# A change to a kernel

A Trainium2 kernel in raw Bass. Each change is traced through the code before it is run; then its result is given, and at the end why.

## The inputs

From the reference program:

~~~python
D_MODEL = 1024
BATCH = 1
SEQ = 256
DEPTH = 2
GRID_W = 64
CTX_LEN = 256
RMS_EPS = 1e-6
ROPE_BASE = 10000.0
FNET_GROUPS = 4
FNET_GROUP_DIM = 64
FNET_WIDTH = FNET_GROUPS * FNET_GROUP_DIM
NA_HEADS = 12
NA_HEAD_DIM = 64
NA_WIDTH = NA_HEADS * NA_HEAD_DIM
NA_KH = 8
NA_KW = 16
NA_KEYW = 2 * NA_KW
NA_NCB = GRID_W // NA_KW
AB_IN = FNET_WIDTH + 3 * NA_WIDTH
AB_OUT = FNET_WIDTH + NA_WIDTH
RET_HEADS = 4
RET_DK = D_MODEL // RET_HEADS
RET_DV = 2 * RET_DK
RET_QK = RET_HEADS * RET_DK
RET_V = RET_HEADS * RET_DV
RET_IN = 2 * RET_QK + 2 * RET_V
RET_CHUNK = 128
N_EXPERTS = 16
N_GROUPS = 4
EXPERTS_PER_GROUP = N_EXPERTS // N_GROUPS
TOP_K = 2
D_EXPERT = D_MODEL // 2
DEPTH_2 = 1
EPS = 1e-6
ATTN_GROUPS = ((128, 1), (512, 4), (2048, 16))
N_GROUPS_2 = 3
HEADS_PER_GROUP = 8
HEAD_DIM = 64
ATTN_WIDTH = HEADS_PER_GROUP * HEAD_DIM
N_ATTN_HEADS = N_GROUPS_2 * HEADS_PER_GROUP
ATTN_QKV_COLS = N_GROUPS_2 * 3 * ATTN_WIDTH
NUM_BUCKETS = 32
REL_MAX_DISTANCE = 1024
def setup_inputs(seed=0):
    out = dict(first_inputs(seed))
    for name, value in second_inputs(seed + 1).items():
        if name != "x":
            out[name + "_2"] = value
    return out
def setup_inputs(seed=0):
    import zlib
    import numpy as np
    out = dict(_drawn_inputs(seed))
    spreads = {}
    factors = {'na_rpb': 8.0,
     'norm_w_2': 3.946,
     'q_norm_w_2': 8.0,
     'k_norm_w_2': 8.0,
     'rel_bias_2': 3.478,
     'lb_fwd_2': 3.077,
     'lb_bwd_2': 3.207,
     'hg_norm_w_2': 8.0}
    for name, (base, spread) in spreads.items():
        noise = np.random.default_rng([zlib.crc32(name.encode()), seed]).standard_normal(out[name].shape)
        drawn = base * np.exp(spread * noise) if base else spread * noise
        out[name] = jnp.asarray(drawn.astype(out[name].dtype))
    for name, factor in factors.items():
        out[name] = (out[name] * factor).astype(out[name].dtype)
    return out
~~~

## The kernel

This version passes the check below. Parts that the changes do not touch are left out, as marked.

~~~python
from contextlib import ExitStack
import numpy as np
import concourse.bass as bass
from concourse import mybir
F32 = mybir.dt.float32
BF16 = mybir.dt.bfloat16
F32R = mybir.dt.float32r
I32 = mybir.dt.int32
U32 = mybir.dt.uint32
ALU = mybir.AluOpType
ACT = mybir.ActivationFunctionType
AX = mybir.AxisListType
P = 128
D = 1024
KT = D // P
# ... lines 16 to 30 left out
EXPERTS = 16
# ... lines 32 to 64 left out
    at, out = 0, {}
# ... lines 66 to 69 left out
CST, CST_N = columns(("ident", P), ("ones", P), ("ones64", P), ("flip", P), ("flip64", P), ("tri", P), ("iota", P), ("tie", 16), ("tok", 8), ("row1", 16), ("fold", 16))
# ... lines 71 to 83 left out
def constants():
    f = np.float32
    i128 = np.arange(P)
    cst = np.zeros((P, CST_N), f)
# ... lines 88 to 95 left out
    cst[:, CST["tok"]] = np.stack([np.tile(i128[:, None], (1, 4)), np.tile(np.arange(4)[None], (P, 1))], -1).reshape(P, 8)
# ... lines 97 to 132 left out
    for g, (window, dil) in enumerate(GROUPS):
# ... lines 134 to 138 left out
    return dict(cst=cst, ca=ca, cb=cb, cc=cc, sel=sel.reshape(EXPERTS, EXPERTS * P))
def build(nc, w_all, h0, smalls, rpb, cst_d, ca_d, cb_d, cc_d, sel_d, toep_d, xtok_d, y_d, out_d):
    ctx = ExitStack()
    with ctx:
        def sb(name, cols):
            return ctx.enter_context(nc.sbuf_tensor(name, [P, cols], F32))
        def sem(name):
            return ctx.enter_context(nc.semaphore(name))
        ps = ctx.enter_context(nc.psum_tensor("ps", [P, 8, 512], F32))
        with nc.sbuf_tensor("ring", [P, SLOTS * BLK], F32) as ring:
            pass
        ring_r = ctx.enter_context(nc.sbuf_tensor("ring_r", [P, SLOTS * BLK], F32R))
        with nc.sbuf_tensor("hT", [P, KT * T], F32) as hT_:
# ... lines 152 to 154 left out
        with nc.sbuf_tensor("XT", [P, KT * T], F32) as XT_:
            pass
        XT = XT_[:, :].rearrange("p (k t) -> p k t", k=KT)
        XT_lo = ctx.enter_context(nc.sbuf_tensor("XT_lo", [P, KT * T], F32R))[:, :].rearrange("p (k t) -> p k t", k=KT)
        cst = sb("cst", CST_N)
# ... lines 160 to 169 left out
        with nc.sbuf_tensor("arena", [P, 30400], F32) as arena:
            pass
        with nc.sbuf_tensor("arena_r", [P, 30400], F32R) as arena_r:
            pass
        with nc.sbuf_tensor("below_lo", [P, 6144], F32), nc.sbuf_tensor("last_lo", [P, 4096], F32R) as last_lo:
            pass
        with nc.sbuf_tensor("reto_xs", [P, 4096], F32R) as reto_xs, nc.sbuf_tensor("below_g", [P, 10240], F32), \
                nc.sbuf_tensor("reto_los", [P, 4096], F32R) as reto_los:
# ... lines 178 to 184 left out
        def area(at, cols):
            assert at + cols <= 30400
            return arena[:, at:at + cols]
# ... lines 188 to 190 left out
        ident = cst[:, CST["ident"]]
        ones = cst[:, CST["ones"]]
        ones64 = cst[:, CST["ones64"]]
        flip, flip64 = cst[:, CST["flip"]], cst[:, CST["flip64"]]
# ... lines 195 to 217 left out
        gated = area(13312, 1024).rearrange("p (b t) -> p b t", b=2)
        hid = area(16384, 2048).rearrange("p (m t) -> p m t", m=4)
        sel = area(18432, 2048).rearrange("p (e m) -> p e m", e=EXPERTS)
# ... lines 221 to 226 stand in the diff
        ey = area(12288, 2048).rearrange("p (b c) -> p b c", b=2)
        ehT_hi, ehT_lo = (area_r(at, 512).rearrange("p (k s) -> p k s", k=4) for at in (0, 512))
        cg = area(0, 8192).rearrange("p (w t c) -> p w t c", w=2, t=4)
# ... lines 230 to 276 left out
        probs2 = [[area(at, 768) for at in pair] for pair in ((26112, 29184), (27648, 28416), (12288, 13056))]
# ... lines 278 to 283 left out
        tok_row = ctx.enter_context(nc.sbuf_tensor("tok_row", [P, 8], I32))
# ... lines 285 to 308 left out
        xt_mm, xt_ev, x_st, sel_rdy, pos_mm, full_rdy, slots_rdy, ix_mm, ix_rdy = map(sem, (
            "xt_mm", "xt_ev", "x_st", "sel_rdy", "pos_mm", "full_rdy", "slots_rdy", "ix_mm", "ix_rdy"))
        f_x, f_xa, f_xd, f_u1, f_u3, f_s, f_h, f_ht, f_he, f_d, f_ya, f_hh, f_cmb, f_cT = map(sem, (
            "f_x", "f_xa", "f_xd", "f_u1", "f_u3", "f_s", "f_h", "f_ht", "f_he", "f_d", "f_ya", "f_hh", "f_cmb", "f_cT"))
        f_c = sem("f_c")
        hi_rdy, lo_rdy, split_used, mr_mm, mr_ev, mt_mm, mt_ev = map(sem, (
            "hi_rdy", "lo_rdy", "split_used", "mr_mm", "mr_ev", "mt_mm", "mt_ev"))
        xg_ld, y_st = ([[sem(f"{n}{i}{j}") for j in range(2)] for i in range(2)] for n in ("xg_ld", "y_st"))
        c_ld = [sem(f"c_ld{i}") for i in range(3)]
# ... lines 318 to 336 left out
        NORM_COLS = [(0, T), (0, T), (0, T), (SEQ, T), (SEQ, T)]
        ROUTER_K = [(0, 2, 4, 6, 1, 3, 5, 7), range(KT)]
        def squares_of(i):
            if i == 1:
# ... lines 341 to 348 stand in the diff
        def na_q(seg, q):
            return slice(seg * SEQ + q * P, seg * SEQ + (q + 1) * P)
        def half(h):
            return slice(HD * (h % 2), HD * (h % 2) + HD)
# ... lines 353 to 474 left out
        def split_signal(n, q):
            return (lo_rdy if q < 3 else w_free[n % SLOTS]), 1
        block = ctx.enter_context(nc.Block())
        @block.sync
        def _(sp):
# ... lines 480 to 482 left out
            sp.dma_start(cst[:, :], cst_d).then_inc(ld_cst, 16)
            for j in range(SLOTS):
                sp.dma_start(slot(j), w_all[j]).then_inc(w_full[j], 16)
            holds = {B_MOE0 + 1: (x_st, 64), B_ADA3 + 2: (y_st[0][1], 128), B_RET: (f_cmb, 3), B_IB + 1: (y_st[1][1], 128), B_Z1: (f_cmb, 6)}
# ... lines 487 to 504 left out
        @block.gpsimd
        def _(pool):
            def gather(layer):
# ... lines 508 to 514 stand in the diff
                        pool.wait_ge(f_x, EXPERTS * layer + e - 1)
                    pool.indirect_dma_start(xg[:, e % 2], None, xtok_d, bass.IndirectOffsetOnAxis(
                        ap=slot_tok[:, e:e + 1].bitcast(U32), axis=0)).then_inc(xg_ld[layer][e % 2], 16)
                for j in range(2):
                    pool.wait_ge(y_st[layer][j], 128)
                for t, (landed, _) in enumerate(tile_ld(layer)):
                    for w in range(2):
                        pool.indirect_dma_start(cg[:, w, t], None, y_d, bass.IndirectOffsetOnAxis(
                            ap=tok_row[:, 4 * w + t:4 * w + t + 1].bitcast(U32), axis=0)).then_inc(landed, 16)
# ... lines 524 to 538 left out
            for i, (hp, q) in enumerate(AT_PAIRS):
# ... lines 540 to 546 left out
        def _(pe):
            def arrive(n):
                pe.wait_ge(w_full[n % SLOTS], 16 * (n // SLOTS + 1))
            def chain(out, pairs):
                for i, (a, b) in enumerate(pairs):
                    last = nc.tensor.matmul(out, a, b, start=(i == 0), stop=(i == len(pairs) - 1))
                return last
# ... lines 554 to 556 left out
            def warm(bank, n):
                some = cst[:, 0:256].bitcast(BF16)
                for _ in range(n):
                    nc.tensor.matmul(ps[:, bank, :], some[:, 0:P], some, start=True, stop=True)
# ... lines 561 to 571 left out
            def mod_cols_of(a, bank, after=1):
# ... lines 573 to 576 left out
                for c in range(4):
                    last = nc.tensor.matmul(ps[:, bank, at + 2 * c:at + 2 * c + 2], rows_of(a)[:, c // 2, c % 2 * P:(c % 2 + 1) * P],
                                            cst[:, CST["fold"]][:, 0:2], start=True, stop=True)
# ... lines 580 to 582 left out
            def three_terms(out, a_hi, a_lo, b_hi, b_lo, first, final):
                for i, (a, b) in enumerate(((a_hi, b_hi), (a_lo, b_hi), (a_hi, b_lo))):
                    last = nc.tensor.matmul(out, a, b, start=(first and i == 0), stop=(final and i == 2))
                return last
            def norm_sum(i, k, first=0, weight=ones, bank=7):
                a, b = NORM_COLS[i]
                pe.wait_ge(nm_sq, KT * i + k + 1)
                last = nc.tensor.matmul(ps[:, bank, 0:b - a], weight, squares_of(i)[:, k], start=(k == first), stop=(k == KT - 1))
                if k == KT - 1:
                    last.then_inc(nm_ms, 1)
            def norm_after(layer, k):
                if layer == 0:
                    norm_sum(2, k)
                else:
                    norm_sum(4, k, weight=sum_w[:, k:k + 1].broadcast_to([P, P]))
# ... lines 598 to 612 left out
            def router(layer):
# ... lines 614 to 617 left out
                for i, k in enumerate(ROUTER_K[layer]):
# ... lines 619 to 632 left out
                for tt in tts:
                    last = nc.tensor.matmul(ps[:, 6, tt * 16:tt * 16 + 16], rt_cols[:, tt * P:(tt + 1) * P],
                                            cst[:, CST["fold"]], start=True, stop=True)
# ... lines 636 to 646 left out
                nt = len(tts)
                chosen = rt[:, 704:704 + 16 * nt]
                nc.tensor.matmul(ps[:, 5, 0:16 * nt], cst[:, CST["tri"]], chosen, start=True, stop=False, skip_group_check=True)
                for j in range(1, nt):
                    nc.tensor.matmul(ps[:, 5, 16 * j:16 * nt], ones, chosen[:, 0:16 * (nt - j)], start=False, stop=(j == nt - 1),
                                     skip_group_check=True)
                chain(ps[:, 5, 64:80], [(ones, chosen[:, 16 * j:16 * j + 16]) for j in tts]).then_inc(pos_mm, 1)
# ... lines 654 to 673 left out
            def routed(layer):
                for s_, n in ((up1, 64), (up3, 64), (hid_rdy, 2), (dn_free, 2), (dn_mm, 128), (gT_mm, 1), (gb_mm, 16)):
                    pe.sem_inc(s_, n)
# ... lines 677 to 688 stand in the diff
                        pe.wait_ge(lo_rdy, e * 9 + (9 * c + 3 * n + q + 1))
                    else:
                        pe.wait_ge(w_free[(base + n) % SLOTS], e + ((base + n) // SLOTS + 1))
                def quarter(e, j, n, q, to, ks, cols, first, final, done=None):
                    quarter_wait(e, n, q)
                    for i, k in enumerate(ks):
                        for m, (x, w) in enumerate(((x_hi, w_hi), (x_lo, w_hi), (x_hi, w_lo))):
# ... lines 696 to 706 stand in the diff
                    last.then_inc(f_x, 1)
                def turn_hidden(j, c2):
                    for k in (2 * c2, 2 * c2 + 1):
                        last = nc.tensor.transpose(ps[:, 4, k * P:(k + 1) * P], eh[:, j, k * P:(k + 1) * P], ident)
                    last.then_inc(f_ht, 1)
                def turn(e, j, first, last_e, half_e):
                    some = not (first and j == 0)
                    pe.wait_ge(f_xa, e + (c + 1))
                    pe.wait_ge(f_xd, e + (c + 1))
# ... lines 716 to 721 left out
                    for q in range(4):
# ... lines 723 to 725 left out
                        if q == 2:
                            pe.wait_ge(f_h, e * 2 + (2 * c + 1))
                            if some:
# ... lines 729 to 735 stand in the diff
                    if some:
                        pe.wait_ge(f_ya, e + c)
                    for k in range(4):
# ... lines 739 to 744 left out
                                               k == 0, k == 3)
                            if k == 3:
                                last.then_inc(f_d, 1)
# ... lines 748 to 755 stand in the diff
                with pe.Fori(1, EXPERTS // 2 - 1) as i:
                    for j in range(2):
                        turn(i * 2 + j, j, False, False, i)
# ... lines 759 to 763 left out
                else:
                    pe.wait_ge(f_ya, 2 * EXPERTS)
                    warm(3, 40)
                for m in range(KT):
                    if m >= 2:
                        pe.wait_ge(f_cT, (KT - 1) * layer + m - 1)
                    for t in range(nt):
# ... lines 771 to 780 left out
                else:
                    warm(3, 16)
            def dense(layer):
                for s_, n in ((f_x, 16), (f_u1, 16), (f_u3, 32), (f_ht, 32), (f_d, 32), (ix_mm, 2), (f_c, 8),
# ... lines 785 to 795 left out
            def experts(layer):
# ... lines 797 to 809 left out
                with pe.Fori(0, EXPERTS) as e:
                    for m in range(4):
                        pe.wait_ge(hid_rdy, e * 4 + (u0 + m + 1))
                        for j, wj, done in ((0, w1, up1), (1, w3, up3)):
                            if m == 0:
                                arrive_e(e, base + j)
                            chain(ps[:, 2 * (m % 2) + j, 0:n],
# ... lines 817 to 821 left out
                    for m in range(8):
                        pe.wait_ge(dn_free, e * 8 + (d0 + m + 1))
                        chain(ps[:, 4 + m % 2, 0:n],
# ... lines 825 to 835 left out
            warm(3, 6)
# ... lines 837 to 854 left out
            for b in range(1, 5):
# ... lines 856 to 863 left out
                if b >= 3:
                    each, first = (4, 14) if b == 3 else (2, 16)
# ... lines 866 to 1000 left out
            for h in range(RET_H):
# ... lines 1002 to 1014 left out
                chain(ps[:, 4, 0:SEQ], [(ones, sqR[:, m]) for m in range(4)]).then_inc(rn_mm, 1)
# ... lines 1016 to 1076 left out
            def gla_scores(h):
                if h >= 2:
                    pe.wait_ge(pt_rdy, h - 1)
                A, B = h % 2, 2 + h % 2
                def part(c, n, at, width, keys, queries, bank=A):
# ... lines 1082 to 1095 left out
                for j in range(2):
                    for d in range(2):
                        pair = slice(64 * j, 64 * j + 64)
# ... lines 1099 to 1251 left out
        def _(act):
# ... lines 1253 to 1274 left out
            def norm_hi(i, k, seg, n, to, both=False):
                act.wait_ge(mod_ready, i + 2)
                act.wait_ge(nm_tmp, NORM_AT[i] + n + 1)
                part = XT[:, k, seg * SEQ:(seg + 1) * SEQ]
                for dst in (to[:, k], part)[:2 if both else 1]:
                    last = nc.scalar.activation(dst, part, ACT.Identity, scale=gains[:, i, k, seg:seg + 1],
                                                bias=modc[:, i // 2, 24 * (i % 2) + k, seg:seg + 1])
                last.then_inc(nm_x, 1)
            def norm_out(i):
                a, b = NORM_COLS[i]
                act.wait_ge(mod_ready, i + 2)
                for n, k in enumerate(ROUTER_K[i // 2]):
                    act.wait_ge(nm_tmp, NORM_AT[i] + n + 1)
                    for seg in range(1) if i == 1 and k % 2 else range(a // SEQ, 2):
                        part = XT[:, k, seg * SEQ:(seg + 1) * SEQ]
                        last = nc.scalar.activation(part, part, ACT.Identity, scale=gains[:, i, k, seg:seg + 1],
                                                    bias=modc[:, i // 2, 24 * (i % 2) + k, seg:seg + 1])
                    last.then_inc(nm_x, 1)
            def router(layer):
                nt = 4 if layer == 0 else 2
                table(ACT.Sigmoid)
                act.wait_ge(rt_mm, 2 * layer + 1)
                nc.scalar.activation(rt_cols[:, 0:nt * P], ps[:, 0, 0:nt * P], ACT.Copy).then_inc(rt_sig, 1)
                for tt in range(nt):
                    act.wait_ge(xt_mm, 4 * layer + tt + 1)
                    nc.scalar.activation(xtok[:, tt], ps[:, 1 + 2 * (tt % 2):3 + 2 * (tt % 2), :].rearrange("p b c -> p (b c)"),
                                         ACT.Copy).then_inc(xt_ev, 1)
                    if tt == 0:
                        act.wait_ge(rt_mm, 2 * layer + 2)
                        nc.scalar.activation(rt[:, 64:64 + 16 * nt], ps[:, 6, 0:16 * nt], ACT.Sigmoid).then_inc(rt_sig, 1)
                    act.wait_ge(xt_ev, 4 * layer + tt + 1)
                    act.dma_start(xtok_d[tt * P:(tt + 1) * P], xtok[:, tt]).then_inc(x_st, 16)
# ... lines 1307 to 1315 left out
            def routed(layer):
# ... lines 1317 to 1320 left out
                def copy_rows(e, j):
                    act.wait_ge(f_x, e + (c + 1))
                    nc.scalar.activation(x_hi[:, j], ps[:, 0:2, :].rearrange("p b (k s) -> p (b k) s", k=4), ACT.Copy).then_inc(f_xa, 1)
                def split(e, n, qs):
                    b = base + n
                    for q in qs:
                        if q == 0:
                            act.wait_ge(w_full[b % SLOTS], e * 16 + 16 * (b // SLOTS + 1))
                        if (n, q) == (1, 3):
                            act.wait_ge(f_u1, e + (c + 1))
                        elif n == 2 and q % 2:
                            act.wait_ge(f_u3, e * 2 + (2 * c + 1 + q // 2))
                        elif q < 3:
                            act.wait_ge(split_used, e * 8 + (8 * c + (1, 4, 7)[n] + (q // 2 if n == 2 else q)))
                        elif layer or not isinstance(e, int) or e:
                            act.wait_ge(f_d, e * 2 + 2 * c)
                        nc.scalar.activation(w_hi[:, q], slot(b, "p (q c) -> p q c", q=4)[:, q], ACT.Copy).then_inc(hi_rdy, 1)
# ... lines 1338 to 1340 left out
                                         ps[:, 4, c2 * 256:c2 * 256 + 256].rearrange("p (k s) -> p k s", k=2),
                                         ACT.Copy).then_inc(f_hh, 1)
                def turn(e, j, first, last_e, half_e):
                    split(e, 1, range(4))
# ... lines 1345 to 1350 stand in the diff
                    if not last_e:
                        copy_rows(e + 1, 1 - j)
                        split(e + 1, 0, range(4))
                    act.wait_ge(f_d, e * 2 + (2 * c + 2))
                    if not first:
                        act.wait_ge(y_st[layer][j], half_e * 16)
# ... lines 1357 to 1359 left out
                split(0, 0, range(4))
# ... lines 1361 to 1378 left out
            def dense(layer):
                for s_, n in ((f_xa, 16), (f_s, 16), (f_ya, 16), (f_hh, 32), (hi_rdy, 192), (y_st[layer][1], 128)):
                    act.sem_inc(s_, n)
                nt = 4 if layer == 0 else 2
                act.wait_ge(gT_mm, layer + 1)
                nc.scalar.activation(gateT[0:EXPERTS, 0:nt * P], ps[0:EXPERTS, 1, 0:nt * P], ACT.Copy).then_inc(gT_ev, 1)
                for e in range(EXPERTS):
                    act.wait_ge(gb_mm, EXPERTS * layer + e + 1)
                    nc.scalar.activation(Gt[:, e, 0:nt * P], ps[:, 2 + e % 4, 0:nt * P], ACT.Copy).then_inc(gb_ev, 1)
# ... lines 1388 to 1730 left out
        def _(dve):
            steps = [0]
            def link(ins):
                steps[0] += 1
                ins.then_inc(dve_step, 1)
                dve.wait_ge(dve_step, steps[0])
            def mods_out(a, bank, at=0):
                dve.wait_ge(mt_mm, 12 if a == 10 else a + 1)
                layer, m = a // 12, 4 * (MOD_ORDER[a] if a < 4 else a % 12)
                nc.vector.tensor_tensor(modc[:, layer, m:m + 4], ps[:, bank, at:at + 8].rearrange("p (m s) -> p m s", s=2),
                                        sm[:, SM["ada_b"]][:, 48 * layer + m:48 * layer + m + 4].unsqueeze(2).broadcast_to([P, 4, 2]),
                                        ALU.add).then_inc(mt_ev, 1)
                if a in (1, 3):
                    dve.wait_ge(mt_ev, a + 1)
                    half_k = slice(m - 8, m - 4)
                    nc.vector.scalar_tensor_tensor(
                        gains[:, 0, half_k], modc[:, 0, m:m + 4], 1.0,
                        sm[:, SM["norm_g"]][:, half_k].unsqueeze(2).broadcast_to([P, 4, 2]), ALU.add, ALU.mult
                    ).then_inc(mod_ready, 1)
                elif a % 6 == 3:
                    dve.wait_ge(mt_ev, a + 1)
                    n = a // 6
                    nc.vector.scalar_tensor_tensor(
                        gains[:, n], modc[:, layer, m - 4:m + 4], 1.0,
                        sm[:, SM["norm_g"]][:, KT * n:KT * (n + 1)].unsqueeze(2).broadcast_to([P, KT, 2]), ALU.add, ALU.mult
                    ).then_inc(mod_ready, 1)
            def norm(i):
# ... lines 1758 to 1765 left out
                for n, k in enumerate(ROUTER_K[i // 2] if i else range(KT)):
# ... lines 1767 to 1776 left out
            def z_split(*ps_):
                for p in ps_:
                    dve.wait_ge(dw_hi, DW_Z + p + 1)
                    nc.vector.tensor_tensor(z_part(p, ring_r), z_part(p, ring), as_f32(z_hi(p)), ALU.subtract).then_inc(dw_lo, 1)
# ... lines 1781 to 1793 left out
            def rank(src, out, q):
                bj = src.unsqueeze(2).broadcast_to([P, q, 4, 4])
                bi = src.unsqueeze(3).broadcast_to([P, q, 4, 4])
                gt = rt[:, 192:192 + 16 * q].rearrange("p (q i j) -> p q i j", q=q, i=4)
                eq = rt[:, 448:448 + 16 * q].rearrange("p (q i j) -> p q i j", q=q, i=4)
                tie = cst[:, CST["tie"]].unsqueeze(1).broadcast_to([P, q, 16])
                nc.vector.tensor_tensor(gt, bj, bi, ALU.is_gt)
                link(nc.vector.tensor_tensor(eq, bj, bi, ALU.is_equal))
# ... lines 1802 to 1804 left out
                link(nc.vector.tensor_reduce(out, eq, AX.X, ALU.add))
            def router(layer):
                nt = 4 if layer == 0 else 2
                q = 4 * nt
                scores = rt[:, 64:64 + 16 * nt]
                biased = rt[:, 128:128 + 16 * nt]
                rk = rt[:, 704:704 + 4 * q]
                gs, grk, den = rt[:, 768:768 + q], rt[:, 800:800 + q], rt[:, 832:832 + nt]
                val = rt[:, 896:896 + 4 * q]
                v3 = lambda x: x.rearrange("p (q j) -> p q j", j=4)
                dve.wait_ge(rt_sig, 2 * layer + 2)
                link(nc.vector.tensor_tensor(biased.rearrange("p (t e) -> p t e", t=nt), scores.rearrange("p (t e) -> p t e", t=nt),
                                             sm[:, SM["router_b"]].unsqueeze(1).broadcast_to([P, nt, 16]), ALU.add))
                rank(v3(biased), v3(rk), q)
                link(nc.vector.tensor_scalar(rk, rk, 1.5, None, ALU.is_lt))
                link(nc.vector.tensor_tensor(val, rk, biased, ALU.mult))
                link(nc.vector.tensor_reduce(gs, v3(val), AX.X, ALU.add))
                rank(v3(gs), v3(grk), nt)
                link(nc.vector.tensor_scalar(grk, grk, 0.5, None, ALU.is_lt))
                nc.vector.tensor_tensor(v3(rk), v3(rk), grk.unsqueeze(2).broadcast_to([P, q, 4]), ALU.mult).then_inc(sel_rdy, 1)
                dve.wait_ge(sel_rdy, layer + 1)
                link(nc.vector.tensor_tensor(val, rk, scores, ALU.mult))
                link(nc.vector.tensor_reduce(den, val.rearrange("p (t e) -> p t e", t=nt), AX.X, ALU.add))
                link(nc.vector.reciprocal(den, den))
                nc.vector.tensor_tensor(rt[:, 0:16 * nt].rearrange("p (t e) -> p t e", t=nt), val.rearrange("p (t e) -> p t e", t=nt),
                                        den.unsqueeze(2).broadcast_to([P, nt, 16]), ALU.mult).then_inc(gate_ready, 1)
                dve.wait_ge(pos_mm, layer + 1)
                link(nc.vector.tensor_reduce(rt2[:, 448:449], ps[:, 5, 64:80], AX.X, ALU.max))
# ... lines 1833 to 1836 left out
            def routed(layer):
# ... lines 1838 to 1840 left out
                nt = 4 if layer == 0 else 2
                c = EXPERTS * layer
                te = lambda x: x.rearrange("p (t e) -> p t e", t=nt)
                n16 = 16 * nt
                chosen, gates = rt[:, 704:704 + n16], rt[:, 0:n16]
                at, val, top = rt2[:, 0:n16], rt2[:, 64:64 + n16], rt2[:, 128:128 + n16]
                tmp, tmp2 = rt2[:, 192:192 + n16], rt2[:, 256:256 + n16]
                rmax, rsum, gmax, gmin = (rt2[:, 320 + 8 * j:320 + 8 * j + nt] for j in range(4))
                link(nc.vector.scalar_tensor_tensor(at, ps[:, 5, 0:n16], 1.0, chosen, ALU.add, ALU.mult))
                link(nc.vector.tensor_scalar(at, at, -1.0, None, ALU.add))
                def hot(t, a, b):
                    shape = [P, b - a, P]
                    return nc.vector.tensor_tensor(slots[:, t, a:b], cst[:, CST["iota"]].unsqueeze(1).broadcast_to(shape),
                                                   at[:, 16 * t + a:16 * t + b].unsqueeze(2).broadcast_to(shape), ALU.is_equal)
# ... lines 1855 to 1884 stand in the diff
                    dve.wait_ge(f_xa, e + (c + 1))
                    nc.vector.tensor_tensor(x_lo[:, j], ps[:, 0:2, :].rearrange("p b (k s) -> p (b k) s", k=4),
                                            as_f32(x_hi[:, j]), ALU.subtract).then_inc(f_xd, 1)
                def split(e, n, qs):
                    for q in qs:
                        dve.wait_ge(hi_rdy, e * 12 + (q0 + 4 * n + q + 1))
                        nc.vector.tensor_tensor(w_lo[:, q], slot(base + n, "p (q c) -> p q c", q=4)[:, q], as_f32(w_hi[:, q]),
                                                ALU.subtract).then_inc(*split_signal(base + n, q))
# ... lines 1893 to 1897 left out
                    nc.vector.tensor_tensor(eh[:, j, cols], es[:, j, cols], ps[:, (1, 3)[c2], 0:256], ALU.mult).then_inc(f_h, 1)
                def hidden_lo(e, c2):
                    dve.wait_ge(f_hh, e * 2 + (2 * c + 1 + c2))
                    nc.vector.tensor_tensor(ehT_lo[:, 2 * c2:2 * c2 + 2],
# ... lines 1902 to 1919 stand in the diff
                with dve.Fori(1, EXPERTS // 2 - 1) as i:
                    for j in range(2):
                        turn(i * 2 + j, j, False, False, i)
# ... lines 1923 to 1928 left out
                for t, (landed, before) in enumerate(tile_ld(layer)):
                    dve.wait_ge(landed, before + 32)
                    link(nc.vector.tensor_scalar(cg[:, 0, t], cg[:, 0, t], gmax[:, t:t + 1], None, ALU.mult))
                    nc.vector.scalar_tensor_tensor(cg[:, 0, t], cg[:, 1, t], gmin[:, t:t + 1], cg[:, 0, t], ALU.mult,
                                                   ALU.add).then_inc(f_cmb, 1)
                t0 = 0 if layer == 0 else SEQ
                for m in range(KT):
                    dve.wait_ge(f_c, KT * layer + m + 1)
                    for seg in range(t0 // SEQ, 2):
                        part = hT[:, m, seg * SEQ:(seg + 1) * SEQ]
                        last = nc.vector.scalar_tensor_tensor(part, ps[:, m % 2, seg * SEQ - t0:(seg + 1) * SEQ - t0],
                                                              modc[:, layer, 40 + m, seg:seg + 1], part, ALU.mult, ALU.add)
                    last.then_inc(f_cT if m < KT - 1 else res_done, 1)
                if layer == 0:
                    late_mods()
# ... lines 1944 to 1950 stand in the diff
                    mods_out(12, 7, 64)
                experts(layer)
                if layer == 0:
# ... lines 1954 to 1958 left out
            def experts(layer):
# ... lines 1960 to 1962 left out
                dve.wait_ge(x_st, 64 if layer == 0 else 96)
# ... lines 1964 to 1980 left out
                for m in range(KT):
                    for seg in range(t0 // SEQ, 2):
                        part = hT[:, m, seg * SEQ:(seg + 1) * SEQ]
                        last = nc.vector.scalar_tensor_tensor(part, acc[:, m, seg * SEQ - t0:(seg + 1) * SEQ - t0],
                                                              modc[:, layer, 40 + m, seg:seg + 1], part, ALU.mult, ALU.add)
# ... lines 1986 to 1999 left out
            nc.vector.tensor_copy(tok_bf[:, :], cst[:, CST["tok"]])
# ... lines 2001 to 2011 left out
            def mix_early(j):
                p, k = mix_half(j)
                dve.wait_ge(dw_hi, j + 1)
                nc.vector.tensor_tensor(mix_lo(p)[:, k], mix_part(p, ring)[:, k], as_f32(mix_hi(p)[:, k]),
                                        ALU.subtract).then_inc(dw_lo, 1)
            def mix_split(p):
                dve.wait_ge(dw_hi, DW_MIX + p + 1)
                nc.vector.tensor_tensor(mix_lo(p), mix_part(p, ring), as_f32(mix_hi(p)), ALU.subtract).then_inc(dw_lo, 1)
            for k in range(KT):
# ... lines 2021 to 2029 left out
                for seg in range(2):
                    part = XT[:, k, seg * SEQ:(seg + 1) * SEQ]
                    last = nc.vector.tensor_scalar(part, part, gains[:, 0, k, seg:seg + 1], modc[:, 0, k, seg:seg + 1],
# ... lines 2033 to 2036 left out
                nc.vector.tensor_tensor(XT_lo[:, k], XT[:, k], as_f32(mix_x[:, k]), ALU.subtract).then_inc(nm_lo, 1)
# ... lines 2038 to 2048 left out
            for q in range(2):
                b = bias_na[:, q].rearrange("p h (r c) -> p (h r) c", c=GRID_W)
                shape = [P, NA_H * ROWS, GRID_W]
                link(nc.vector.tensor_tensor(b, b, ca[:, CA["keep"]].unsqueeze(1).broadcast_to(shape), ALU.mult))
                bias_rdy = nc.vector.tensor_tensor(b, b, ca[:, CA["shut"]].unsqueeze(1).broadcast_to(shape), ALU.add)
# ... lines 2054 to 2058 left out
            def mixo_split(p):
                n = B_MIXO + p // 4
                dve.wait_ge(dw_hi, DW_MO + p + 1)
                nc.vector.tensor_tensor(part_of(n, p % 4, False, ring_r), part_of(n, p % 4, False, ring), as_f32(mo_w[p % 5]),
                                        ALU.subtract).then_inc(dw_lo, 1)
            def mixo_x(k):
                dve.wait_ge(xo_hi, k + 1)
                nc.vector.tensor_tensor(XT_lo[:, k], XT[:, k], as_f32(mo_x[:, k]), ALU.subtract).then_inc(nm_lo, 1)
# ... lines 2067 to 2091 left out
            for m in range(8):
# ... lines 2093 to 2096 left out
                for seg in range(2):
                    part = hT[:, m, seg * SEQ:(seg + 1) * SEQ]
# ... lines 2099 to 2104 left out
            def norm_lo(i, k, seg, n, hi, scaled=False):
                dve.wait_ge(nm_x, NORM_AT[i] + n + 1)
                part = XT[:, k, seg * SEQ:(seg + 1) * SEQ]
# ... lines 2108 to 2110 left out
                nc.vector.tensor_tensor(XT_lo[:, k, seg * SEQ:(seg + 1) * SEQ], part, as_f32(hi[:, k]), ALU.subtract).then_inc(nm_lo, 1)
            def ret_split(p):
                n = B_RET + p // 4
                dve.wait_ge(dw_hi, DW_RET + p + 1)
                nc.vector.tensor_tensor(part_of(n, p % 4, p // 4 in RET_V, ring_r), part_of(n, p % 4, p // 4 in RET_V, ring),
                                        as_f32(ret_hi(p)), ALU.subtract).then_inc(dw_lo, 1)
# ... lines 2117 to 2180 left out
            def reto_split(p):
                dve.wait_ge(dw_hi, DW_RETO + p + 1)
                nc.vector.tensor_tensor(reto_part(p, ring_r), reto_part(p, ring), as_f32(reto_hi(p)), ALU.subtract).then_inc(dw_lo, 1)
            def reto_rows(h):
                dve.wait_ge(xo_hi, KT + h + 1)
                nc.vector.tensor_tensor(reto_lo[:, 4 * h:4 * h + 4], gR[:, 4 * h:4 * h + 4], as_f32(reto_x[:, 4 * h:4 * h + 4]),
                                        ALU.subtract).then_inc(nm_lo, 1)
# ... lines 2188 to 2226 left out
            for k in range(KT + 1):
# ... lines 2228 to 2230 left out
                if k:
                    dve.wait_ge(nm_x, NORM_AT[4] + k)
                    nc.vector.tensor_tensor(XT_lo[:, k - 1, LAT], XT[:, k - 1, LAT], as_f32(z_x[:, k - 1]),
                                            ALU.subtract).then_inc(nm_lo, 1)
# ... lines 2235 to 2301 left out
            nc.vector.tensor_tensor(v16(32), a[:, 1], v16(0), ALU.subtract).then_inc(lb_s, 1)
# ... lines 2303 to 2357 left out
            for p in range(61, 89):
                z_split(p)
                if 69 < p < 86 and p % 2 == 0:
                    k = (p - 70) // 2
                    dve.wait_ge(xo_hi, KT + RET_H + k + 1)
                    nc.vector.tensor_tensor(g_lo[:, k], g_b[:, k], as_f32(g_hi[:, k]), ALU.subtract).then_inc(nm_lo, 1)
# ... lines 2364 to 2372 left out
            def last_split(p):
                dve.wait_ge(dw_hi, DW_LAST + p + 1)
                nc.vector.tensor_tensor(last_part(p, ring_r), last_part(p, ring), as_f32(last_hi(p)), ALU.subtract).then_inc(dw_lo, 1)
            def attended_lo(hp):
                dve.wait_ge(xo_hi, 2 * KT + RET_H + hp + 1)
                nc.vector.tensor_tensor(at_lo[:, hp], z2[:, hp], as_f32(at_hi[:, hp]), ALU.subtract).then_inc(nm_lo, 1)
# ... lines 2379 to 2381 left out
            for i in range(len(AT_PAIRS) + 3):
# ... lines 2383 to 2400 left out
                if i >= 3:
# ... lines 2402 to 2404 left out
                    part = z2[:, hp, q * P:(q + 1) * P]
                    nc.vector.tensor_tensor(part, part, ps[:, 7, 0:P], ALU.mult).then_inc(sx_ev, 1)
# ... lines 2407 to 2421 left out
            def summed_lo(m):
                dve.wait_ge(xo_hi, 2 * KT + RET_H + 4 + m + 1)
                nc.vector.tensor_tensor(zg_lo[:, m], zgA[:, m], as_f32(zg_hi[:, m]), ALU.subtract).then_inc(nm_lo, 1)
# ... lines 2425 to 2499 left out
~~~

## The check

Each version is built for the chip and then run in the instruction-level simulator with its race detector on. The run must end, and the outputs must be finite and agree with the reference within bounds. A version can fail by a data race, a semaphore race, a deadlock, NaN or inf, wrong values, a read of memory that it has not written, or a refusal by the build. The simulator fills memory that was never written with NaN and refuses most reads of bytes that still belong to an earlier tile. The race detector takes semaphore waits and drains, with what follows from them, as order. Queue order serves between TensorE's matmuls and transposes, except in the row-tile case below; on another engine it does not order a compute instruction's write after an earlier compute instruction's read, whatever the distance. It also counts as data races, when nothing orders them, two engines on one PSUM bank and 32-partition quadrant, reads included; two matmuls from different row tiles of one tiling mode into one bank and quadrant; and two Pool instructions in which different Q7 cores both read or both write the same 16 partitions, the cores being counted from each operand's start partition. A wait on an engine's compute instruction covers its earlier compute instructions. Most reads of SBUF or PSUM bytes last written under another tensor's name are refused, padding included.

## Change 1, to the kernel above

~~~diff
--- before.py
+++ after.py
@@ -221,6 +221,7 @@
         gateT = area(20480, 512)
         xtok = area(0, 4096).rearrange("p (t c) -> p t c", t=4)
         slots = area(4096, 4096).bitcast(BF16).rearrange("p (t e s) -> p t e s", t=4, e=EXPERTS)
+        first_slots = area(8192, 512).rearrange("p (t s) -> p t s", t=4)
         xg = area(8192, 2048).rearrange("p (b c) -> p b c", b=2)
         es = area(10240, 1024).rearrange("p (b f) -> p b f", b=2)
         eh = area(11264, 1024).rearrange("p (b f) -> p b f", b=2)
@@ -341,8 +342,8 @@
                 return area(0, 4096).rearrange("p (k t) -> p k t", k=KT)
             return XT[:, :, CTX] if i == 4 else XT[:, :, slice(*NORM_COLS[i])]
         def tile_ld(layer):
-            return ((c_ld[0], 0), (xg_ld[0][0], 128), (xg_ld[0][1], 128), (c_ld[2], 0)) if layer == 0 else \
-                ((c_ld[1], 0), (xg_ld[1][0], 128))
+            return ((c_ld[0], 0), (xg_ld[0][0], 112), (xg_ld[0][1], 128), (c_ld[2], 0)) if layer == 0 else \
+                ((c_ld[1], 0), (xg_ld[1][0], 112))
         NA_PAIRS = [(seg, hp, q) for seg in (1, 0) for hp in range(NA_H // 2) for q in range(2)]
         AT_PAIRS = [(hp, q) for hp in range(AT_H // 2) for q in range(2)]
         AT0 = len(NA_PAIRS)
@@ -508,7 +509,7 @@
                 nt = 4 if layer == 0 else 2
                 pool.wait_ge(ix_rdy, 2 * layer + 1)
                 pool.wait_ge(x_st, 64 if layer == 0 else 96)
-                for e in range(EXPERTS):
+                for e in range(1, EXPERTS):
                     if e == 2:
                         pool.wait_ge(ix_rdy, 2 * layer + 2)
                     if e >= 2:
@@ -677,12 +678,20 @@
                 nt = 4 if layer == 0 else 2
                 c = EXPERTS * layer
                 base = B_MOE0 if layer == 0 else B_MOE1
-                for part, es_ in enumerate((range(2), range(2, EXPERTS))):
-                    pe.wait_ge(slots_rdy, 2 * layer + part + 1)
+                def list_rows(part, es_):
+                    pe.wait_ge(slots_rdy, 3 * layer + part + 1)
                     for e in es_:
-                        last = chain(ps[:, 6, 2 * e:2 * e + 2],
+                        last = chain(ps[:, 7, 160 + 2 * e:162 + 2 * e],
                                      [(slots[:, t, e], tok_bf[:, 2 * t:2 * t + 2]) for t in range(nt)])
                     last.then_inc(ix_mm, 1)
+                def pick_rows():
+                    pe.wait_ge(slots_rdy, 3 * layer + 1)
+                    for k in range(KT):
+                        if k == 2:
+                            list_rows(1, range(1, 2))
+                        last = chain(ps[:, k // 4, (k % 4) * P:(k % 4 + 1) * P],
+                                     [(xtok[:, t, k * P:(k + 1) * P], first_slots[:, t]) for t in range(nt)])
+                    last.then_inc(f_x, 1)
                 q0 = 12 * c
                 def quarter_wait(e, n, q):
                     if q < 3:
@@ -696,11 +705,10 @@
                             last = nc.tensor.matmul(to, x[:, j, k], w[:, q, i * cols:(i + 1) * cols],
                                                     start=(first and i == 0 and m == 0), stop=(final and i == len(ks) - 1 and m == 2))
                     last.then_inc(split_used if done is None else done, 1)
-                def turn_rows(e, j, half_e, first):
-                    pe.wait_ge(xg_ld[layer][j], half_e * 16 + 16)
-                    if not first:
-                        pe.wait_ge(f_xa, e + c)
-                        pe.wait_ge(f_xd, e + c)
+                def turn_rows(e, j, half_e):
+                    pe.wait_ge(xg_ld[layer][j], half_e * 16 + 16 * j)
+                    pe.wait_ge(f_xa, e + c)
+                    pe.wait_ge(f_xd, e + c)
                     for k in range(KT):
                         last = nc.tensor.transpose(ps[:, k // 4, (k % 4) * P:(k % 4 + 1) * P],
                                                    xg[:, j, k * P:(k + 1) * P], ident)
@@ -729,7 +737,9 @@
                                 pe.wait_ge(f_he, e * 2 + 2 * c)
                             turn_hidden(j, 0)
                     if not last_e:
-                        turn_rows(e + 1, 1 - j, half_e + j, False)
+                        turn_rows(e + 1, 1 - j, half_e + j)
+                    if first and j == 0:
+                        list_rows(2, range(2, EXPERTS))
                     pe.wait_ge(f_h, e * 2 + (2 * c + 2))
                     pe.wait_ge(f_he, e * 2 + (2 * c + 1))
                     turn_hidden(j, 1)
@@ -748,8 +758,9 @@
                         if k < 3:
                             last.then_inc(split_used, 1)
                 pe.wait_ge(xt_ev, 4 * layer + nt)
-                warm(3, 8)
-                turn_rows(0, 0, 0, layer == 0)
+                if layer == 1:
+                    warm(3, 6)
+                pick_rows()
                 warm(3, 5)
                 for j in range(2):
                     turn(j, j, True, False, 0)
@@ -1345,6 +1356,8 @@
                     act.wait_ge(f_u1, e + (c + 1))
                     nc.scalar.activation(es[:, j], ps[:, 2, :], ACT.Silu).then_inc(f_s, 1)
                     split(e, 2, (0, 1, 2))
+                    if first and j == 0:
+                        act.wait_ge(x_st, 64 if layer == 0 else 96)
                     hidden_hi(e, 0)
                     split(e, 2, (3,))
                     hidden_hi(e, 1)
@@ -1855,30 +1868,28 @@
                 def tokens(part, a, b):
                     dve.wait_ge(ix_mm, 2 * layer + part)
                     pair = rt2[:, 384 + 2 * a:384 + 2 * b].rearrange("p (e h) -> p e h", h=2)
-                    link(nc.vector.tensor_copy(pair, ps[:, 6, 2 * a:2 * b].rearrange("p (e h) -> p e h", h=2)))
+                    link(nc.vector.tensor_copy(pair, ps[:, 7, 160 + 2 * a:160 + 2 * b].rearrange("p (e h) -> p e h", h=2)))
                     nc.vector.scalar_tensor_tensor(slot_tok[:, a:b], pair[:, :, 1], float(P), pair[:, :, 0], ALU.mult,
                                                    ALU.add).then_inc(ix_rdy, 1)
+                first_at = at.rearrange("p (t e) -> p t e", t=nt)[:, :, 0:1].broadcast_to([P, nt, P])
+                nc.vector.tensor_tensor(first_slots[:, 0:nt], cst[:, CST["iota"]].unsqueeze(1).broadcast_to([P, nt, P]), first_at,
+                                        ALU.is_equal).then_inc(slots_rdy, 1)
                 for t in range(nt):
-                    last = hot(t, 0, 2)
-                last.then_inc(slots_rdy, 1)
-                hot(0, 2, EXPERTS)
-                tokens(1, 0, 2)
-                for t in range(1, nt):
-                    last = hot(t, 2, EXPERTS)
+                    last = hot(t, 1, 2)
                 last.then_inc(slots_rdy, 1)
                 link(nc.vector.tensor_tensor(te(tmp), te(ps[:, 5, 0:n16]), cst[:, CST["row1"]].unsqueeze(1).broadcast_to([P, nt, 16]), ALU.add))
-                link(nc.vector.tensor_tensor(val, tmp, chosen, ALU.mult))
-                nc.vector.tensor_reduce(rsum, te(val), AX.X, ALU.add)
-                link(nc.vector.tensor_reduce(rmax, te(val), AX.X, ALU.max))
-                nc.vector.tensor_scalar(tok_row[:, 0:nt], rmax, -1.0, None, ALU.add)
-                link(nc.vector.tensor_tensor(te(top), te(val), rmax.unsqueeze(2).broadcast_to([P, nt, 16]), ALU.is_equal))
-                link(nc.vector.tensor_tensor(rsum, rsum, rmax, ALU.subtract))
-                nc.vector.tensor_scalar(tok_row[:, 4:4 + nt], rsum, -1.0, None, ALU.add)
-                link(nc.vector.tensor_tensor(tmp, top, gates, ALU.mult))
-                link(nc.vector.tensor_tensor(tmp2, gates, tmp, ALU.subtract))
-                nc.vector.tensor_reduce(gmax, te(tmp), AX.X, ALU.add)
-                link(nc.vector.tensor_reduce(gmin, te(tmp2), AX.X, ALU.add))
-                tokens(2, 2, EXPERTS)
+                def weights_of_rows():
+                    link(nc.vector.tensor_tensor(val, tmp, chosen, ALU.mult))
+                    nc.vector.tensor_reduce(rsum, te(val), AX.X, ALU.add)
+                    link(nc.vector.tensor_reduce(rmax, te(val), AX.X, ALU.max))
+                    nc.vector.tensor_scalar(tok_row[:, 0:nt], rmax, -1.0, None, ALU.add)
+                    link(nc.vector.tensor_tensor(te(top), te(val), rmax.unsqueeze(2).broadcast_to([P, nt, 16]), ALU.is_equal))
+                    link(nc.vector.tensor_tensor(rsum, rsum, rmax, ALU.subtract))
+                    nc.vector.tensor_scalar(tok_row[:, 4:4 + nt], rsum, -1.0, None, ALU.add)
+                    link(nc.vector.tensor_tensor(tmp, top, gates, ALU.mult))
+                    link(nc.vector.tensor_tensor(tmp2, gates, tmp, ALU.subtract))
+                    nc.vector.tensor_reduce(gmax, te(tmp), AX.X, ALU.add)
+                    link(nc.vector.tensor_reduce(gmin, te(tmp2), AX.X, ALU.add))
                 q0 = 12 * c
                 base = B_MOE0 if layer == 0 else B_MOE1
                 def copy_rows(e, j):
@@ -1902,18 +1913,32 @@
                                             ps[:, 4, c2 * 256:c2 * 256 + 256].rearrange("p (k s) -> p k s", k=2),
                                             as_f32(ehT_hi[:, 2 * c2:2 * c2 + 2]), ALU.subtract).then_inc(f_he, 1)
                 def turn(e, j, first, last_e, half_e):
-                    split(e, 1, range(4))
+                    begin = first and j == 0
+                    if begin:
+                        for t in range(1, nt):
+                            split(e, 1, range(4 * (t - 1) // (nt - 1), 4 * t // (nt - 1)))
+                            last = hot(t, 2, EXPERTS)
+                        last.then_inc(slots_rdy, 1)
+                    else:
+                        split(e, 1, range(4))
                     gate_half(e, j, 0)
                     split(e, 2, (0, 1))
                     hidden_lo(e, 0)
                     gate_half(e, j, 1)
                     split(e, 2, (2,))
+                    if begin:
+                        tokens(2, 2, EXPERTS)
                     hidden_lo(e, 1)
                     split(e, 2, (3,))
                     if not last_e:
                         copy_rows(e + 1, 1 - j)
                         split(e + 1, 0, range(4))
-                split(0, 0, range(4))
+                    if begin:
+                        weights_of_rows()
+                split(0, 0, (0,))
+                tokens(1, 1, 2)
+                split(0, 0, (1, 2, 3))
+                hot(0, 2, EXPERTS)
                 copy_rows(0, 0)
                 for j in range(2):
                     turn(j, j, True, False, 0)
@@ -1944,7 +1969,7 @@
                 steps.append(steps[0])
             def dense(layer):
                 for s_, n in ((f_xd, 16), (f_h, 32), (f_he, 32), (f_cT, KT - 1), (f_cmb, 4 if layer == 0 else 2),
-                              (ix_rdy, 2), (slots_rdy, 2), (lo_rdy, 144)):
+                              (ix_rdy, 2), (slots_rdy, 3), (lo_rdy, 144)):
                     dve.sem_inc(s_, n)
                 after, steps[0] = steps.pop(), steps.pop()
                 if layer == 0:
~~~

### Trace

1. The hunks in order.
   - `first_slots` is new at arena columns 8192..8703, over `xg[:, 0]`.
   - `tile_ld` bases for `xg_ld[*][0]` go from 128 to 112.
   - The gather loop starts at e=1.
   - PE: row lists move from bank 6 to bank 7 columns 160..191, and `pick_rows` uses banks 0 and 1. `turn_rows` gets new waits, and list 2 moves into turn 0. The start sequence and its `warm` calls change.
   - ACT gets an `x_st` wait before `hidden_hi(0, 0)`.
   - DVE builds `first_slots` and one `hot` part, then spreads `hot`, `tokens(2)` and `weights_of_rows` over turn 0. `slots_rdy` now rises by 3 per layer, and the dense increment matches.

2. Does `first_slots` collide with a gather? Gather e=1 writes `xg[:, 1]` at 9216..10239, which is clear. Gather e=2 writes 8192..9215 after `pool.wait_ge(f_x, EXPERTS * layer + e - 1)`, which is `f_x` >= 16*layer+1. That count comes from the last matmul of `pick_rows`, the only reader of `first_slots`. Gather e=3 needs `f_x` >= 2, which ends the read of `xg[:, 1]`. In layer 1 the area belonged to an earlier phase. Some of its users there are in omitted lines, and DVE writes after `pos_mm` of that layer.

3. Gather counts. Odd experts 1..15 give 8 gathers, 128 on `xg_ld[layer][1]`. Even experts 2..14 give 7, 112 on `xg_ld[layer][0]`. The combine gathers then reach 112+32 and 128+32, as `tile_ld` states for layer 0. Layer 1 uses only (`xg_ld[1][0]`, 112).
   - `turn_rows(1, 1, 0)` waits 0+16, the first odd gather.
   - `turn_rows(2, 0, 1)` waits 16+0, the first even one.
   - Middle, e=6 with j=0: `turn_rows(7, 1, 3)` waits 48+16=64, the fourth odd gather.
   - Last: `turn_rows(15, 1, 7)` waits 128.

   Each wait names every gather issued so far on that semaphore. The next gather on it waits for the `f_x` that follows this read, so partial completions of two DMAs cannot mix.

4. Are the picked rows right? `xtok[:, t, k*P:(k+1)*P]` is [token, feature] and stationary; `first_slots[:, t]` is [token, slot] and moving. The product is [feature, slot], the layout that the transposes of `xg` gave. `at` is position or -1, so unused slots give zero columns. Both operands are F32 under the arena name. ACT writes `xtok`, covered by `pe.wait_ge(xt_ev, 4 * layer + nt)`, and DVE's `first_slots` is covered by `slots_rdy` >= 3*layer+1. The shape [P, nt, P] agrees on both sides. Each k lies in one bank, 128 columns wide.

5. Banks 0 and 1 lose the layer 1 `f_xa`/`f_xd` wait. The preceding readers in the layer are ACT's `rt_cols` copy from bank 0 and the `xtok` copies from banks 1..4. All precede the last `xt_ev`, and a wait on an engine's compute instruction covers its earlier compute instructions. Closed.

6. `slots_rdy` by hand in layer 0: `first_slots` makes 1, `hot(3, 1, 2)` makes 2, and the last `hot(3, 2, 16)` makes 3. PE waits for 1, 2, 3. In layer 1 the values are 4, 5, 6. The quarter ranges for nt=4 are (0,1), (1,2), (2,4); for nt=2 the single range is (0,4). All four quarters are split once, and `hot(0, 2, EXPERTS)` stands before `copy_rows(0, 0)`, so every t is covered. `slot_tok[:, 0]` is no longer written, and no gather reads it.

7. Bank 7. The first list is read by `tokens(1, 1, 2)`; PE then writes bank 7 again in `list_rows(2, ...)`. Could DVE still be reading? The third `slots_rdy` increment stands after `tokens(1, ...)` in DVE's stream, and its copy is linked, so PE's wait covers that read. During `tokens(2, ...)` PE can run ahead to `turn_hidden` in bank 4 and the down matmuls, whose bank lines are omitted. The Trainium skill treats any two engines on one bank and quadrant as a collision, so a down output in bank 7 would matter; no printed line puts it there. Printed uses of bank 7 are the norm sums and `mods_out(12, 7, 64)`. The norm sums lie outside the turns. The list chains are closed groups and no other group printed here is open in bank 7 while they run, so their `start` destroys no partial sum printed here.

8. Bank 5. DVE's read of `ps[:, 5, 0:n16]` into `tmp` stays before `split(0, 0, (0,))`. A down matmul of turn 0 needs `lo_rdy` and `f_he` from later DVE instructions, so it comes after that read. The part moved into `weights_of_rows` reads only `rt` and `rt2`.

9. `tok_row` is now written after the second `ix_rdy`, which used to cover it. Does the pool still see it? Before the combine gathers the pool waits for `y_st[layer][j]` >= 128 on both j. The last store follows `f_d` of experts 14 and 15, whose matmuls wait for `lo_rdy` from DVE splits after `weights_of_rows`. Those splits cover the earlier DVE writes, so the chain DVE, PE, ACT, DMA, pool holds. `gmax` and `gmin` are read by DVE after its last link.

10. DVE hazards inside the moved block: `val` is linked before `rsum`, the linked `rmax` covers `rsum`, and the rewrite of `tmp` follows the linked read of `tmp`. `tokens(1)` uses `rt2[386:388]` and `tokens(2)` uses 388..415, which are disjoint. No link is called inside `dve.Fori`, since `begin` is false there.

11. Overwriting `xtok`. `ehT_hi` at 0..511 and `ehT_lo` at 512..1023 lie over `xtok[:, 0]`, which the stores to `xtok_d` read. Expert 0 no longer comes through a gather, so its old order after `x_st` is gone. ACT's new wait, 64 or 96 (six stores of 16), precedes `hidden_hi(0, 0)`; DVE's write follows `f_hh`. PE's reads ended before `f_x`, which ACT's row copy waits for. The addresses of `x_hi`, `x_lo`, `w_hi` and `w_lo` are omitted, so overlap of these with `xtok` or the later-read `slots` cannot be settled.

12. Is there a cycle? DVE needs `ix_mm` 1 after its first quarter. PE issues that at k=2, needing only `slots_rdy` 2 and `xt_ev`. `tokens(1)` frees gather 1, and `pick_rows` frees both row copies. PE reaches `list_rows(2)` after `turn_rows(1)`, which needs gather 1, `f_xa` and `f_xd` >= 1 and the first `f_h`; none needs `tokens(2)`. DVE at `tokens(2)` has already given `slots_rdy` 3 and both gate halves. PE then reaches hidden half 1, and `hidden_lo(e, 1)` follows. Gather 2 waits for `ix_rdy` 2 and is needed only at turn 1. No cycle is found.

13. Dense path: `f_x` 16 equals 1+15, `ix_mm` 2 and `ix_rdy` 2 are unchanged, and `slots_rdy` is 3 on both paths.

14. Forecast: every printed count and order closes. The riskiest new access is the early write of `ehT_hi` over `xtok` while its store may be in flight, and `act.wait_ge(x_st, 64 if layer == 0 else 96)` closes it. Residual doubt lies in omitted addresses and banks. A pass is expected.

Verdict before the run: it passes the check (chance of passing: 80 in 100).

### Result

The version passed the check.

## Why change 1 passed

A near version failed with a data race:

~~~text
RaceCondition: Single-core race (core 0)
WRITE(arena_r) without proper synchronization with prior op READ(arena) that updates x_st to 80, but this WRITE only waited on x_st >= 64. The prior op is SDMA packets on HWDGE queue of Activation (qActDynamicHW) engines 0,1,2,3,4,5,6,7,8,9,10,11,12,13,14,15 (#36 on engine 0).
Prior Instruction I-11563 : ACT DMACopy wait:S[xt_ev]>=5 out=[dt.float32@xtok_d_set:[[1024, 128], [1, 1024]]] in=[dt.float32@arena_set:[[30400, 128], [1, 1024]]] queue=qActDynamicHW mode=Copy oob_is_err=True cce_op=AluOpType.bypass single_packet=False ant_dge_precooked=True  update:S[x_st]+=16
[cut]
~~~

From that version to this one:

~~~diff
--- before.py
+++ after.py
@@ -1357,4 +1357,6 @@
                     nc.scalar.activation(es[:, j], ps[:, 2, :], ACT.Silu).then_inc(f_s, 1)
                     split(e, 2, (0, 1, 2))
+                    if first and j == 0:
+                        act.wait_ge(x_st, 64 if layer == 0 else 96)
                     hidden_hi(e, 0)
                     split(e, 2, (3,))
~~~

The fragile place is expert 0's hidden copy. `ehT_hi` covers arena columns 0..511 and `ehT_lo` 512..1023. Both lie over `xtok[:, 0]`, columns 0..1023, which the DMA to `xtok_d` reads.

Before the change, `pool.wait_ge(x_st, 64 if layer == 0 else 96)` stood before expert 0's gather. `turn_rows` waited for that gather, `f_x` followed it, and ACT and DVE waited on `f_x` or on what came after. `pick_rows` takes expert 0 straight from `xtok`, so that path is gone. ACT's new wait before `hidden_hi(0, 0)` replaces it, and DVE's `hidden_lo` follows through `f_hh`.

The near version lacks only that wait. In its message, I-11563 waits for `xt_ev` >= 5 and raises `x_st` to 80, so it is layer 1's first store (64+16). The message is cut, and its printed part names no writing instruction. It is likely `hidden_hi(0, 0)`, since the added wait stands directly before it. Layer 1 has two stores, so 96 covers both.

Layer 0 likely kept an order through `B_MOE0 + 1: (x_st, 64)` in `holds` and ACT's `w_full` wait; the lines that apply `holds` are left out. `holds` has no `x_st` entry for layer 1.

The message gives the deciding rule for this pair: the write must be ordered, by its own engine's wait or through another engine's, after the count that the reading DMA produces. The Trainium skill agrees that a DMA's completion semaphore gives its order. A chip was not run.

The trace in hindsight. The forecast was right. Step 11 decided it: it found the lost gather path and the new wait, with 64 for layer 0 and 96 for layer 1, six stores of 16.

Step 7 is false in "Printed uses of bank 7 are the norm sums and `mods_out(12, 7, 64)`". The attention code also prints a read of `ps[:, 7, 0:P]`.

Step 7 rested on left-out bank lines for the down matmuls, and step 11 left the addresses of `x_hi`, `x_lo`, `w_hi` and `w_lo` open. The pass settles for the simulator that neither causes a detected race.

To carry over. When a change replaces a DRAM gather by a direct read of the on-chip source, check which later writes over that source were ordered after its store only through the gather's semaphore wait, and recount that wait for each layer.
